# A change to a kernel

A Trainium2 kernel in raw Bass. Each change is traced through the code before it is run; then its result is given, and at the end why.

## The inputs

From the reference program:

~~~python
D_MODEL = 1024
BATCH = 1
SEQ = 2048
DEPTH = 1
CHUNK = 64
Q_BLOCK = 128
N_MEM = 256
EPS = 1e-6
ROPE_THETA = 500000.0
SB_HEADS = 8
SB_HEAD_DIM = D_MODEL // 16
SB_WIDTH = SB_HEADS * SB_HEAD_DIM
DF_HEADS = 4
DF_QK_DIM = D_MODEL // 32
DF_V_DIM = 2 * DF_QK_DIM
DF_WIDTH = DF_HEADS * DF_V_DIM
DF_ROT_DIMS = DF_QK_DIM // 4
MEM_HEADS = 4
MEM_HEAD_DIM = D_MODEL // 16
MEM_WIDTH = MEM_HEADS * MEM_HEAD_DIM
MIX_WIDTH = SB_WIDTH + DF_WIDTH + MEM_WIDTH
PROJ_SIZES = (SB_WIDTH, SB_WIDTH, SB_WIDTH, SB_WIDTH,
              2 * DF_HEADS * DF_QK_DIM, 2 * DF_HEADS * DF_QK_DIM,
              DF_WIDTH, DF_WIDTH,
              MEM_WIDTH, MEM_WIDTH)
PROJ_WIDTH = sum(PROJ_SIZES)
kernel_name = 'hymba_stickbreak_diffattn_memxattn_block'
_drawn_inputs = setup_inputs
def setup_inputs(seed: int = 0) -> dict:
    key = jax.random.key(seed)
    ks = jax.random.split(key, 12)
    f32 = jnp.float32
    x = jax.random.normal(ks[0], (BATCH, SEQ, D_MODEL), f32)
    mem = jax.random.normal(ks[1], (BATCH, N_MEM, D_MODEL), f32)
    offset = jax.random.randint(ks[2], (BATCH, 1), 0, 4096, dtype=jnp.int32)
    positions = (offset + jnp.arange(SEQ, dtype=jnp.int32)[None, :]).astype(jnp.int32)
    w_in = jax.random.normal(ks[3], (DEPTH, D_MODEL, PROJ_WIDTH), f32) * D_MODEL ** -0.5
    w_mem_kv = jax.random.normal(ks[4], (DEPTH, D_MODEL, 2 * MEM_WIDTH), f32) * D_MODEL ** -0.5
    w_out = jax.random.normal(ks[5], (DEPTH, MIX_WIDTH, D_MODEL), f32) * MIX_WIDTH ** -0.5
    g_pre = 1.0 + 0.02 * jax.random.normal(ks[6], (DEPTH, D_MODEL), f32)
    g_post = 1.0 + 0.02 * jax.random.normal(ks[7], (DEPTH, D_MODEL), f32)
    g_mem = 1.0 + 0.02 * jax.random.normal(ks[8], (DEPTH, D_MODEL), f32)
    g_subln = 1.0 + 0.02 * jax.random.normal(ks[9], (DEPTH, DF_V_DIM), f32)
    df_lambda = 0.1 * jax.random.normal(ks[10], (DEPTH, 4, DF_QK_DIM), f32)
    return {'x': x, 'mem': mem, 'positions': positions, 'w_in': w_in, 'w_mem_kv': w_mem_kv,
            'w_out': w_out, 'g_pre': g_pre, 'g_post': g_post, 'g_mem': g_mem,
            'g_subln': g_subln, 'df_lambda': df_lambda}
def setup_inputs(seed=0):
    import zlib
    import numpy as np
    out = dict(_drawn_inputs(seed))
    spreads = {}
    factors = {'g_post': 4.056, 'g_mem': 8.0, 'g_subln': 5.688, 'df_lambda': 4.744}
    for name, (base, spread) in spreads.items():
        noise = np.random.default_rng([zlib.crc32(name.encode()), seed]).standard_normal(out[name].shape)
        drawn = base * np.exp(spread * noise) if base else spread * noise
        out[name] = __import__('jax').numpy.asarray(drawn.astype(out[name].dtype))
    for name, factor in factors.items():
        out[name] = (out[name] * factor).astype(out[name].dtype)
    return out
~~~

## The kernel

This version passes the check below. Parts that the changes do not touch are left out, as marked.

~~~python
from contextlib import ExitStack
import math
import numpy as np
import concourse.bass as bass
from concourse import mybir
F32 = mybir.dt.float32
F32R = mybir.dt.float32r
BF16 = mybir.dt.bfloat16
I32 = mybir.dt.int32
ACT = mybir.ActivationFunctionType
ALU = mybir.AluOpType
AXX = mybir.AxisListType.X
P = 128
D = 1024
S = 2048
DC = D // P
SB = S // P
TQ = 512
NT = S // TQ
NMEM = 256
EPS = 1e-6
HD = 64
SB_H, DF_H, M_H = 8, 4, 4
DQ = 32
V_W = (SB_H + DF_H) * HD
WIDE, NARROW = 256, 128
N_V, N_G = V_W // WIDE, D // WIDE
C_SB = N_V + N_G
C_MK = C_SB + SB_H
C_X = C_MK + 4
NEG = -1e30
Z_MAX = 44.0
THETA = 500000.0
LAMBDA_INIT = 0.8 - 0.6 * math.exp(-0.3 * 0)
SB_STEPS = [(t, kb, max(0, kb - 4 * t)) for t in range(NT) for kb in range(4 * t + 4)]
N_ST = len(SB_STEPS)
SB_LAST = {t: max(i for i, s in enumerate(SB_STEPS) if s[0] == t) for t in range(NT)}
Z_BANK = (0, 1, 2, 3, 6)
SB_LEAD = 5
SB_PROJECT = ((0, 3, 14), (1, 0, 25), (1, 1, 32), (1, 2, 39))
SB_SPLIT = 18
SB_MULS = [i for i, s in enumerate(SB_STEPS) if s[1] > 0]
X_ITEMS = [(kind, k, n) for kind, k in (("m", 0), ("d", 0), ("d", 1), ("m", 1), ("d", 2), ("d", 3)) for n in range(NT)]
N_X = len(X_ITEMS) // NT
X_SLOT = (-1, -1, 0, 1, 3, 4, 5, 6, 7, 8, 9, 10, 12, 13, 14, 15, 17, 18, 19, 20, 22, 23, 24, 25)
X_BANK = (7, 5)
X_PAIRED = 6
X_AT = {s: [e for e in range(len(X_ITEMS)) if X_SLOT[e] == s] for s in range(-3, 40)}
X_D = [e for e, item in enumerate(X_ITEMS) if item[0] == "d"]
X_M = [e for e, item in enumerate(X_ITEMS) if item[0] == "m"]
X_SPLIT = {X_SLOT[NT * k + NT - 1]: k + 1 for k in range(N_X - 1)}
N_MT = (M_H // 2) * SB
N_SL = DF_H * SB // 2
UNITS = 6
GROUPS = (4, 4, 3, 3, 3)
GROUP_AT = tuple(sum(GROUPS[:g]) for g in range(len(GROUPS)))
N_GR = len(GROUPS)
PAIR = (SB + 1) * P
KEYS = 8 * P
def df_pair(s):
    k = s % (SB // 2)
    return s // (SB // 2), SB - 1 - k, k
def df_units(s):
    h, big, small = df_pair(s)
    return ([(big, first, first, keys, m) for m in range(2) for first, keys in ((0, KEYS), (KEYS, (big + 1) * P - KEYS))]
            + [(small, (big + 1) * P, 0, (small + 1) * P, m) for m in range(2)])
def df_blocks(s, g):
    h, big, small = df_pair(s)
    every = [(0, big, kb) for kb in range(big + 1)] + [(1, small, kb) for kb in range(small + 1)]
    return every[GROUP_AT[g]:GROUP_AT[g] + GROUPS[g]]
EVAC_ACT = (0, 2, 4)
def evacs(G, on_act):
    return sum((g % N_GR in EVAC_ACT) == on_act for g in range(G))
OUT_ROWS = [row for k in range(SB // 2) for row in (SB - 1 - k, k)]
WO_SLOT = {5 + 3 * k: k for k in range(DC)}
def build(nc, x, mem, positions, w_wide, w_narrow, w_out, g_pre, g_post, g_mem, g_subln,
          df_lambda, const_sq, const_col, out):
    ctx = ExitStack()
    with ctx:
        def sb(name, shape, dt, stack=ctx):
            return stack.enter_context(nc.sbuf_tensor(name, shape, dt))
        def sem(name):
            return ctx.enter_context(nc.semaphore(name))
        def dram(name, shape):
            return nc.dram_tensor(name, shape, F32, kind="Internal").ap()
        v_scr = dram("v_scr", (SB_H + DF_H, S, HD))
        gate_scr = dram("gate_scr", (S, D))
        y_scr = dram("y_scr", (S, D))
        rot_scr = dram("rot_scr", (2, P, S))
        qk_scr = dram("qk_scr", (DF_H, 2, P, S))
        ident = sb("ident", [P, P], F32)
# ... lines 92 to 101 left out
        with ExitStack() as a:
            p2 = sb("p2", [P, 2, PAIR], F32, a)
            at = sb("at", [P, 3, TQ], F32, a)
            osb = sb("osb", [P, 2, 4, HD], F32, a)
            osq = sb("osq", [P, 4, HD], F32, a)
# ... lines 107 to 113 left out
        ps = ctx.enter_context(nc.psum_tensor("ps", [P, 8, 512], F32))
# ... lines 115 to 128 left out
                sb_s = sb("sb_s", [P, S], F32R, a)
# ... lines 130 to 161 left out
        def w_hi(cols, dc):
            return w_hl[:, dc * cols:(dc + 1) * cols]
        def w_lo(cols, dc):
            return w_hl[:, (DC + dc) * cols:(DC + dc + 1) * cols]
        def raw(cols, dc):
            return w_raw[:, dc * cols:(dc + 1) * cols]
        spare = w_hl[:, 2 * DC * NARROW:].rearrange("p (a u n) -> p a u n", a=2, u=2)
        hi_tmp, lo_tmp = spare[:, 0], spare[:, 1]
        X_SUM, X_SRC = 4, 5
        psf = ps[:].rearrange("p b n -> p (b n)")
        def m_col(k, i):
            return small[:, 8 + 8 * k + 2 * (i % 4):10 + 8 * k + 2 * (i % 4)]
        def m_values(k):
            return ps[:, 2 * ((k + 1) % 2), NMEM:NMEM + 2 * HD]
        def df_ps(j):
            return psf[:, (j % 3) * KEYS:(j % 3 + 1) * KEYS]
        def df_stat(s, k, n=1):
            return small[:, 128 + 20 * (s % 3) + k:128 + 20 * (s % 3) + k + n]
        def df_rc(b):
            return small[:, 192 + 4 * (b % 3):196 + 4 * (b % 3)]
        def df_tmp(k, n):
            return small[:, 208 + k:208 + k + n]
        cos_sin = (w_raw[:, DC * NARROW:].rearrange("p (a n) -> p a n", a=2), cs_odd)
        def norm_col(k, t):
            return small[:, 8 + 8 * k + 2 * (t % 4):9 + 8 * k + 2 * (t % 4)]
        def col(k, u, n=1):
            return small[:, 8 + 8 * k + 4 * u:8 + 8 * k + 4 * u + n]
# ... lines 189 to 195 left out
        pos_in, trig_ch, trig_val, trig_out = sem("pos_in"), sem("trig_ch"), sem("trig_val"), sem("trig_out")
        sp_ps, sp_act, sp_dve = sem("sp_ps"), sem("sp_act"), sem("sp_dve")
        sb_z, sb_e, sb_ln, sb_sp, sb_hi, sb_lo, sb_cum, sb_w, sb_o, sb_acc, sb_ch = (
            sem("sb_" + n) for n in ("z", "e", "ln", "sp", "hi", "lo", "cum", "w", "o", "acc", "ch"))
# ... lines 200 to 231 left out
        def _(sp):
# ... lines 233 to 239 left out
            def load_x(t):
                if t >= 4:
                    sp.wait_ge(h_rows, t - 3)
                sp.dma_start(xb[:, t % 4, :], x[t * P:(t + 1) * P, :]).then_inc(x_in[t % 4], 16)
            def store_v(c, b):
                sp.wait_ge(vg_ok, 8 * c + 8 + b + 1)
                for r in range(2):
                    sp.dma_start(v_rows[4 * c:4 * c + 4, :, 2 * b + r, :].rearrange("h p d -> p h d"),
                                 ring[:, b % 2, r * WIDE:(r + 1) * WIDE].rearrange("p (h d) -> p h d", h=4)
                                 ).then_inc(vg_out[b % 2], 16)
# ... lines 250 to 271 left out
            def store_gates(c):
                for b in range(8):
                    sp.wait_ge(vg_ok, c * 8 + (N_V * 8 + 8 + b + 1))
                    for r in range(2):
                        s = (2 * b + r) * P
                        sp.dma_start(gate_scr[s:s + P, bass.ts(c, WIDE)],
                                     ring[:, b % 2, r * WIDE:(r + 1) * WIDE]).then_inc(vg_out[b % 2], 16)
            with sp.Fori(0, N_G - 1) as c:
                sp.wait_ge(w_lo_ok, c * DC + (N_V + 1) * DC)
                sp.dma_start(w_raw[:], w_wide[c + (N_V + 1)]).then_inc(w_raw_in, 16)
                store_gates(c)
            sp.wait_ge(w_lo_ok, C_SB * DC)
            sp.dma_start(w_raw_n, w_narrow[0]).then_inc(w_raw_in, 16)
            sp.wait_ge(trig_val, 2)
# ... lines 286 to 291 left out
            def load_v(h, first, end):
                sp.dma_start(v1[:, first:end, 0:HD], v_rows[h][:, first:end, :]).then_inc(sb_v[first > 0], 16)
            def stick(h, more):
                sp.wait_ge(w_lo_ok, h * DC + (C_SB + 1) * DC)
                sp.dma_start(w_raw_n, w_narrow[h + 1]).then_inc(w_raw_in, 16)
                for t in range(NT):
                    if t == NT - 1 and more:
                        sp.wait_ge(sb_o, h * N_ST + (1 + SB_STEPS.index((NT - 1, 4, 0))))
                        load_v(h + 1, 0, 4)
                        sp.wait_ge(sb_o, h * N_ST + (1 + N_ST))
                        load_v(h + 1, 4, SB)
                    sp.wait_ge(sb_acc, 1 + h * N_ST + (SB_LAST[t] + 1))
                    sp.dma_start(y_rows[t][:, :, bass.ts(h, HD)], acc[:, t % 2]).then_inc(sb_yout[t % 2], 16)
# ... lines 305 to 314 left out
            for c in range(C_MK, C_X + 1):
                sp.wait_ge(w_lo_ok, (c + 1) * DC)
                sp.dma_start(w_raw_n, w_narrow[c + 1 - C_SB]).then_inc(w_raw_in, 16)
            def load_cos_sin(f):
                if f >= 2:
                    sp.wait_ge(df_t1, f - 1)
                    sp.wait_ge(df_t2, f - 1)
                n = X_ITEMS[X_D[f]][2]
                for q in range(2):
                    sp.dma_start(cos_sin[f % 2][:, q, :], rot_scr[q, :, n * TQ:(n + 1) * TQ]).then_inc(df_cs[f % 2], 16)
            def store_qk(f):
                _, h, n = X_ITEMS[X_D[f]]
                cols = slice(n * TQ, (n + 1) * TQ)
                sp.wait_ge(df_hi, f + 1)
                sp.dma_start(qk_scr[h, 0, :, cols], hi_tmp[:, f % 2, :].bitcast(F32)).then_inc(qk_out[f % 2], 16)
                sp.wait_ge(df_lo, f + 1)
                sp.dma_start(qk_scr[h, 1, :, cols], lo_tmp[:, f % 2, :].bitcast(F32)).then_inc(qk_out[f % 2], 16)
            def load_qk(h):
                u, half = h % 2, S // 2
                for part, dst, row, first in ((0, df_k, 2 * DQ, 0), (0, df_q, 0, half), (1, df_k, 2 * DQ, half), (2, df_q, 0, 0)):
                    cols = slice(first, first + half)
                    for r, hl in enumerate((0, 1, 0) if dst is df_k else (0, 0, 1)):
                        sp.dma_start(dst[u][r * DQ:(r + 1) * DQ, :, cols].bitcast(F32),
                                     qk_scr[h, hl, row:row + 2 * DQ, cols].rearrange("(m p) s -> p m s", m=2)
                                     ).then_inc(df_in[u][part], 16)
            def load_df_v(h):
                dst = v2[:] if h % 2 else v1[:, :, 0:HD]
                sp.dma_start(dst, v_rows[h + SB_H]).then_inc(df_v[h % 2], 16)
            for f in range(2):
                load_cos_sin(f)
            for slot in range(N_MT + 4):
                if slot - 1 in X_SPLIT and X_SPLIT[slot - 1] + 1 < N_X:
                    k = X_SPLIT[slot - 1] + 1
                    sp.wait_ge(w_lo_ok, (C_X + k) * DC)
                    sp.dma_start(w_raw_n, w_narrow[C_X + k - C_SB]).then_inc(w_raw_in, 16)
                i = slot - 3
                if 0 <= i < N_MT:
# ... lines 352 to 361 left out
                if slot == X_SLOT[-1] + 3:
                    for u in range(2):
                        sp.wait_ge(qk_out[u], 32 * NT // 2)
                    sp.wait_ge(x_pj, len(X_ITEMS))
                    load_qk(0)
# ... lines 367 to 372 left out
            def load_wo(k):
                if k >= 2:
                    sp.wait_ge(wo_lo_ok, k - 1)
                sp.dma_start(w_raw[:, (k % 2) * D:(k % 2 + 1) * D], w_out[k * P:(k + 1) * P, :]).then_inc(wo_in[k % 2], 16)
            def load_y(i):
                row, first = OUT_ROWS[i], (DF_H - 1) * SB // 4
                if i == 0:
                    for q in range(2):
                        sp.wait_ge(sb_yout[q], 1 + 16 * SB_H * NT // 2)
                        sp.wait_ge(m_yout[q], 16 * N_MT // 2)
                    sp.wait_ge(df_yout[1], 64 * first // 2)
                    sp.wait_ge(df_z, (DF_H - 1) * 8 * UNITS)
                if i < 4:
                    sp.wait_ge(df_yout[0], 64 * (first // 2 + 1))
                sp.dma_start(gb[:, i % 4, :], gate_scr[row * P:(row + 1) * P, :]).then_inc(o_in[i % 4], 16)
                sp.dma_start(yb[:, i % 4, :], y_scr[row * P:(row + 1) * P, :]).then_inc(o_in[i % 4], 16)
# ... lines 389 to 414 left out
            def load_xr(i):
                if i >= 2:
                    sp.wait_ge(o_fin, i - 1)
                sp.dma_start(xr[:, i % 2, :], x[OUT_ROWS[i] * P:(OUT_ROWS[i] + 1) * P, :]).then_inc(o_xr[i % 2], 16)
            def store(i):
                sp.wait_ge(o_fin, i + 1)
                sp.dma_start(out[OUT_ROWS[i] * P:(OUT_ROWS[i] + 1) * P, :], ob[:, i % 2, :]).then_inc(o_out[i % 2], 16)
# ... lines 422 to 435 left out
        def _(pe):
            pe.wait_ge(const_ok, 6)
            def transposes(t):
                pe.wait_ge(h_rows, t + 1)
                for dc in range(DC):
                    if dc % 4 == 0 and t >= 2:
                        pe.wait_ge(ht_lo_ok, 2 * (t - 2) + dc // 4 + 1)
                    mm = pe.transpose(ps[:, 2 * (t % 2) + dc // 4, (dc % 4) * P:(dc % 4 + 1) * P],
                                      hb[:, t % 3, dc * P:(dc + 1) * P], ident[:])
                mm.then_inc(ht_ps, 1)
# ... lines 446 to 467 left out
            with pe.Fori(1, N_V + N_G) as c:
                for b in range(8):
# ... lines 470 to 481 left out
                    mm.then_inc(vg_ps, 1)
            def project(c, n, bank, done, part=None):
                for dc in range(DC) if part is None else range(2 * part, 2 * part + 2):
                    if n == 0:
                        pe.wait_ge(w_lo_ok, c * DC + (dc + 1))
                    cols = slice(n * TQ, (n + 1) * TQ)
                    pe.matmul(ps[:, bank, :], w_hi(NARROW, dc), ht_hi[:, dc, cols], start=(dc == 0), stop=False)
                    pe.matmul(ps[:, bank, :], w_hi(NARROW, dc), ht_lo[:, dc, cols], start=False, stop=False)
                    mm = pe.matmul(ps[:, bank, :], w_lo(NARROW, dc), ht_hi[:, dc, cols], start=False, stop=(dc == DC - 1))
                    if n == NT - 1 and dc < DC - 1:
                        mm.then_inc(w_free, 1)
                if part in (None, 3):
                    mm.then_inc(done, 1)
            def sb_scores(h, i):
                t, kb, j0 = SB_STEPS[i % N_ST]
                if kb == 0:
                    n = i // N_ST * NT + t + 1
                    pe.wait_ge(sp_act, h * 12 + 3 * n)
                    pe.wait_ge(sp_dve, h * 8 + 2 * n)
                if i >= 5:
                    pe.wait_ge(sb_w, h * N_ST + (i - 4))
                z = ps[:, Z_BANK[i % 5], j0 * P:TQ]
                cols = slice(t * TQ + j0 * P, (t + 1) * TQ)
                diag = kb >= 4 * t
                pe.matmul(z, sb_s[:, kb * P:(kb + 1) * P], sb_ma[:, cols], start=True, stop=False)
                mm = pe.matmul(z, sb_s[:, kb * P:(kb + 1) * P], sb_mb[:, cols], start=False, stop=True)
                if diag:
                    mm = pe.matmul(ps[:, Z_BANK[i % 5], j0 * P:(j0 + 1) * P], ident_b[:], sb_mask[:], start=False, stop=True,
                                   skip_group_check=True)
                mm.then_inc(sb_z, 1)
            def sb_sums(h, i):
                j0 = SB_STEPS[i % N_ST][2]
                pe.wait_ge(sb_lo, h * N_ST + (i + 1))
                for part in (sp_hi, ring_r):
                    mm = pe.matmul(ps[:, Z_BANK[i % 5], j0 * P:TQ], negtri[:], part[:, i % 4, j0 * P:TQ], start=False, stop=True,
                                   skip_group_check=True)
                mm.then_inc(sb_cum, 1)
            def sb_values(h, i):
                t, kb, j0 = SB_STEPS[i % N_ST]
                if i % N_ST == 0:
                    pe.wait_ge(sb_v[0], h * 16 + (16 * (i // N_ST) + 16))
                if i == SB_STEPS.index((1, 4, 0)):
                    pe.wait_ge(sb_v[1], h * 16 + 16)
                pe.wait_ge(sb_acc, 1 + h * N_ST + max(0, i - 1))
                pe.wait_ge(sb_w, h * N_ST + (i + 1))
                for j in range(j0, 4):
                    mm = pe.matmul(ps[:, 4 + i % 2, j * (HD + 1):(j + 1) * (HD + 1)], ring[:, 4 + i % 2, j * P:(j + 1) * P],
                                   v1[:, kb, :], start=True, stop=True)
                mm.then_inc(sb_o, 1)
            pe.wait_ge(vg_ok, 8 * (N_V + N_G + 1))
            def sb_slot(h, i, more):
                for ahead, n, at in SB_PROJECT:
                    if at <= i < at + 4 and (more or not ahead):
                        if i == at:
                            k = ahead * NT + n
                            pe.wait_ge(sp_act, h * 12 + 3 * k)
                            pe.wait_ge(sp_dve, h * 8 + 2 * k)
                        project(h + (C_SB + ahead), n, 7, sp_ps, i - at)
                if more or i < N_ST:
                    sb_scores(h, i)
                if 3 <= i and (more or i < N_ST + 3):
                    sb_sums(h, i - 3)
                if 4 <= i and (more or i < N_ST + 4):
                    sb_values(h, i - 4)
            for n in range(2):
                if n:
                    pe.wait_ge(sp_act, 3)
                    pe.wait_ge(sp_dve, 2)
                project(C_SB, n, 7, sp_ps)
            pe.wait_ge(sb_zero, 1)
            for i in range(SB_LEAD):
                if i == 0:
                    pe.wait_ge(sp_act, 6)
                    pe.wait_ge(sp_dve, 4)
                if i < 4:
                    project(C_SB, 2, 7, sp_ps, i)
                sb_slot(0, i, True)
            with pe.Fori(0, SB_H - 1) as h:
                for i in range(SB_LEAD, SB_LEAD + N_ST):
                    sb_slot(h, i, True)
            for i in range(SB_LEAD, SB_LEAD + N_ST):
                sb_slot(SB_H - 1, i, False)
            for b in range(2):
                pe.wait_ge(mm_h, b + 1)
                for dc in range(DC):
                    if dc % 4 == 0 and b == 1:
                        pe.wait_ge(mm_lo, dc // 4 + 1)
                    mm = pe.transpose(ps[:, dc // 4, (dc % 4) * P:(dc % 4 + 1) * P], mem_h[:, dc * P:(dc + 1) * P], ident[:])
                mm.then_inc(mm_ps, 1)
            pe.wait_ge(mm_lo, 4)
            for k in range(4):
                if k >= 2:
                    pe.wait_ge(mm_ka, k - 1)
                    pe.wait_ge(mm_kd, 2)
                for dc in range(DC):
                    pe.wait_ge(w_lo_ok, (C_MK + k) * DC + dc + 1)
                    for b in range(2 if k >= 2 else 1):
                        first, end = dc == 0, dc == DC - 1
                        if k < 2:
                            dst, rows = ps[:, 2 + k, 0:NMEM], slice(0, NMEM)
                            pe.matmul(dst, w_hi(NARROW, dc), mt_hi[:, dc, rows], start=first, stop=False)
                            pe.matmul(dst, w_hi(NARROW, dc), mt_lo[:, dc, rows], start=False, stop=False)
                            mm = pe.matmul(dst, w_lo(NARROW, dc), mt_hi[:, dc, rows], start=False, stop=end)
                        else:
                            dst, rows = ps[:, 2 * k + b, 0:P], slice(b * P, (b + 1) * P)
                            pe.matmul(dst, mt_hi[:, dc, rows], w_hi(NARROW, dc), start=first, stop=False)
                            pe.matmul(dst, mt_hi[:, dc, rows], w_lo(NARROW, dc), start=False, stop=False)
                            mm = pe.matmul(dst, mt_lo[:, dc, rows], w_hi(NARROW, dc), start=False, stop=end)
                    if dc < DC - 1:
                        mm.then_inc(w_free, 1)
                mm.then_inc(mm_kv, 1)
            def x_project(e):
                if e >= 2:
                    differential = sum(x <= e - 2 for x in X_D)
                    if e - 2 in X_D:
                        pe.wait_ge(df_x, differential)
                    else:
                        pe.wait_ge(m_qlo, e - 1 - differential)
                project(C_X + e // NT, X_ITEMS[e][2], X_BANK[e % 2], x_pj)
            def x_exchange(f):
                pe.wait_ge(df_t2, f)
                pe.wait_ge(df_x, f + 1)
                pe.matmul(ps[:, X_PAIRED, :], rotperm[:], ring[:, X_SRC, :], start=True, stop=True).then_inc(df_px, 1)
            pe.wait_ge(mm_kd, 2)
            pe.wait_ge(mm_ka, 4)
            for e in X_AT[-1]:
# ... lines 608 to 645 left out
            def df_scores(s, j):
# ... lines 647 to 650 left out
                U = s * UNITS + j
# ... lines 652 to 669 left out
            def wait_evac(G):
                if G % N_GR in EVAC_ACT:
                    pe.wait_ge(df_at_a, evacs(G + 1, True))
                else:
                    pe.wait_ge(df_at_d, evacs(G + 1, False))
            def df_turn(s, g):
                if not 0 <= s < N_SL:
                    return
                G = s * N_GR + g
# ... lines 679 to 689 left out
            def df_values(G):
# ... lines 691 to 699 left out
                for n, (r, row, kb) in enumerate(df_blocks(s, g)):
                    o0 = (2 * (s % 2) + r) * P
                    v = v2[:, kb, :] if h % 2 else v1[:, kb, 0:HD]
                    mm = pe.matmul(ps[0:HD, 7, o0:o0 + P], v, at[:, G % 3, n * P:(n + 1) * P], start=(kb == 0), stop=(kb == row))
                mm.then_inc(df_o, 1)
            def df_turn_back(s):
                if s % 2 or not 0 <= s < N_SL:
                    return
                b = s // 2
                pe.wait_ge(df_oc, b + 1)
                wait_evac((2 * b + 3) * N_GR - 1 if 2 * b + 3 <= N_SL else N_SL * N_GR - 1)
                for r4 in range(4):
                    mm = pe.transpose(ps[:, 6, r4 * HD:(r4 + 1) * HD], ots[:, r4 * P:(r4 + 1) * P], ident[0:HD, 0:HD])
                mm.then_inc(df_ot, 1)
# ... lines 714 to 731 left out
            def out_transposes(i):
                u = i % 2
                pe.wait_ge(o_yg, i + 1)
                for dc in range(DC):
                    if dc % 4 == 0 and i >= 2:
                        pe.wait_ge(o_tlo, 2 * (i - 2) + dc // 4 + 1)
                    mm = pe.transpose(ps[:, 2 * u + dc // 4, (dc % 4) * P:(dc % 4 + 1) * P],
                                      yb[:, i % 4, dc * P:(dc + 1) * P], ident[:])
                mm.then_inc(o_tps, 1)
            def out_products(i):
                u = i % 2
                pe.wait_ge(o_tlo, 2 * i + 2)
                for g in range(2):
                    if i >= 2:
                        pe.wait_ge(o_n, 2 * (i - 2) + g + 1)
                    dst, cols = ps[:, 4 + 2 * u + g, :], slice(g * 512, (g + 1) * 512)
                    for dc in range(DC):
                        pe.matmul(dst, yt_hi[:, u, dc, :], wo_hi[:, dc, cols], start=(dc == 0), stop=False)
                        pe.matmul(dst, yt_hi[:, u, dc, :], wo_lo[:, dc, cols], start=False, stop=False)
                        mm = pe.matmul(dst, yt_lo[:, u, dc, :], wo_hi[:, dc, cols], start=False, stop=(dc == DC - 1))
                    mm.then_inc(o_ps, 1)
# ... lines 753 to 761 left out
        def _(act):
            act.preload_act_table_set("natural_log_exp_and_others")
            def split_hi(c, cols, dc, free, whole=False):
                if dc == 0:
                    act.wait_ge(w_raw_in, c * 16 + 16)
                if free is not None:
                    done, value = free
                    if dc < DC - 1 and not whole:
                        act.wait_ge(w_free, c * (DC - 1) + (dc + 1 - (DC - 1)))
                    else:
                        act.wait_ge(done, value)
                nc.scalar.activation(w_hi(cols, dc), raw(cols, dc), ACT.Copy).then_inc(w_hi_ok, 1)
            def rsqrt_of(var, ln, y0, var_ok, n, ln_ok, y0_ok):
                act.wait_ge(var_ok, n)
                nc.scalar.activation(ln, var, ACT.Ln).then_inc(ln_ok, 1)
                act.wait_ge(ln_ok, n)
                nc.scalar.activation(y0, ln, ACT.Exp, scale=-0.5).then_inc(y0_ok, 1)
            def norm_square(t):
                act.wait_ge(x_in[t % 4], 16 * (t // 4) + 16)
                if t >= 3:
                    act.wait_ge(ht_ps, 1 + t - 2)
                nc.scalar.activation(hb[:, t % 3, :], xb[:, t % 4, :], ACT.Square, accum_out=norm_col(0, t)).then_inc(x_sq, 1)
            def norm_hi(t):
                act.wait_ge(ht_ps, 1 + t + 1)
                for g in range(2):
                    nc.scalar.activation(ht_hi[:, 4 * g:4 * g + 4, t * P:(t + 1) * P],
                                         ps[:, 2 * (t % 2) + g, :].rearrange("p (c s) -> p c s", c=4), ACT.Copy).then_inc(ht_hi_ok, 1)
            def values_out(c, b):
                act.wait_ge(vg_out[b % 2], 1 + 128 * c + 32 * (b // 2))
                act.wait_ge(vg_ps, 8 * c + b + 1)
                nc.scalar.activation(ring[:, b % 2, :], ps[:, b if c else 4 + b % 4, :], ACT.Copy).then_inc(vg_ok, 1)
# ... lines 793 to 808 left out
            def vg_last(c):
                return (vg_ps, c * 8)
# ... lines 811 to 824 left out
            def gates(c, cols):
                for b in range(8):
                    if b == 7:
                        for dc in range(DC):
                            split_hi(c + (N_V + 1), cols, dc, (vg_ps, c * 8 + (N_V * 8 + 8)), whole=cols == NARROW)
                    act.wait_ge(vg_ok, c * 8 + (N_V * 8 + 8 + b - 1))
                    act.wait_ge(vg_ps, c * 8 + (N_V * 8 + b + 1))
                    nc.scalar.activation(ring[:, 2 + b % 2, :], ps[:, b, :], ACT.Exp, scale=-1.0).then_inc(vg_e, 1)
            with act.Fori(0, N_G - 1) as c:
                gates(c, WIDE)
            gates(N_G - 1, NARROW)
            def sb_exp_z(h, i):
                j0 = SB_STEPS[i % N_ST][2]
                if i >= 4:
                    act.wait_ge(sb_cum, h * N_ST + (i - 3))
                act.wait_ge(sb_z, h * N_ST + (i + 1))
                nc.scalar.activation(ring[:, i % 4, j0 * P:], ps[:, Z_BANK[i % 5], j0 * P:], ACT.Exp).then_inc(sb_e, 1)
            def sb_log(h, i):
                j0 = SB_STEPS[i % N_ST][2]
                act.wait_ge(sb_e, h * N_ST + (i + 1))
                nc.scalar.activation(ring[:, i % 4, j0 * P:], ring[:, i % 4, j0 * P:], ACT.Ln, bias=1.0).then_inc(sb_ln, 1)
            def sb_exp_w(h, i):
                j0 = SB_STEPS[i % N_ST][2]
                if i >= 2:
                    act.wait_ge(sb_o, 1 + h * N_ST + (i - 1))
                act.wait_ge(sb_cum, h * N_ST + (i + 1))
                nc.scalar.activation(ring[:, 4 + i % 2, j0 * P:], ps[:, Z_BANK[i % 5], j0 * P:], ACT.Exp).then_inc(sb_w, 1)
            def sb_stack_hi(h, n, k):
                cols = slice(n % NT * TQ, (n % NT + 1) * TQ)
                act.wait_ge(sp_ps, h * NT + (n + 1))
                dst, src, scale = ((sb_ma[0:HD, cols], ps[0:HD, 7, :], HD ** -0.5), (sb_s[HD:P, cols], ps[HD:P, 7, :], 1.0),
                                   (sb_ma[HD:P, cols], ps[0:HD, 7, :], HD ** -0.5))[k]
                nc.scalar.activation(dst, src, ACT.Copy, scale=scale).then_inc(sp_act, 1)
            def sb_slot(h, i, more):
                if 1 <= i and (more or i <= N_ST):
                    sb_log(h, i - 1)
                if more or i < N_ST:
                    sb_exp_z(h, i)
                if 3 <= i and (more or i < N_ST + 3):
                    sb_exp_w(h, i - 3)
                for ahead, n, at in SB_PROJECT:
                    if at + 4 <= i < at + 6 and (more or not ahead):
                        for k in (0, 1) if i == at + 4 else (2,):
                            sb_stack_hi(h, ahead * NT + n, k)
                if SB_SPLIT <= i < SB_SPLIT + DC:
                    split_hi(h + (C_SB + 1), NARROW, i - SB_SPLIT, (sp_ps, h * NT + NT))
            act.wait_ge(trig_out, 32)
            for q in range(2):
                act.wait_ge(vg_out[q], 1 + 32 * 4 * (N_V + N_G))
            for n in range(2):
                for k in range(3):
                    sb_stack_hi(0, n, k)
            for i in range(SB_LEAD):
                sb_slot(0, i, True)
            for k in range(3):
                sb_stack_hi(0, 2, k)
            with act.Fori(0, SB_H - 1) as h:
                for i in range(SB_LEAD, SB_LEAD + N_ST):
                    sb_slot(h, i, True)
            for i in range(SB_LEAD, SB_LEAD + N_ST):
                sb_slot(SB_H - 1, i, False)
            for b in range(2):
                act.wait_ge(mm_in, 32 + 16 * b)
                if b:
                    act.wait_ge(mm_ps, 1)
                nc.scalar.activation(mem_h, mem_x, ACT.Square, accum_out=col(0, b)).then_inc(mm_sq, 1)
                rsqrt_of(col(1, b), col(2, b), col(3, b), mm_ch, 5 * b + 1, mm_ln, mm_y0) if b == 0 else None
                if b:
                    act.wait_ge(mm_ch, 6)
                    nc.scalar.activation(col(2, 1), col(1, 1), ACT.Ln).then_inc(mm_ln, 1)
                    act.wait_ge(mm_ln, 2)
                    nc.scalar.activation(col(3, 1), col(2, 1), ACT.Exp, scale=-0.5).then_inc(mm_y0, 1)
                act.wait_ge(mm_ps, b + 1)
                for g in range(2):
                    nc.scalar.activation(mt_hi[:, 4 * g:4 * g + 4, b * P:(b + 1) * P],
                                         ps[:, g, :].rearrange("p (c s) -> p c s", c=4), ACT.Copy).then_inc(mm_hi, 1)
            for k in range(4):
                for dc in range(DC):
                    split_hi(C_MK + k + 1, NARROW, dc, (mm_kv, k + 1))
                act.wait_ge(mm_kv, k + 1)
                if k < 2:
                    nc.scalar.activation(km_hi[:, k, :], ps[:, 2 + k, 0:NMEM], ACT.Copy).then_inc(mm_ka, 1)
                else:
                    nc.scalar.activation(vm[:, :, (k - 2) * P:(k - 1) * P], ps[:, 2 * k:2 * k + 2, 0:P], ACT.Copy).then_inc(mm_ka, 1)
            def x_move(e):
                kind, k, n = X_ITEMS[e]
                act.wait_ge(x_pj, e + 1)
                if kind == "m":
                    if k:
                        act.wait_ge(m_s, 4 * n + 4)
                    nc.scalar.activation(qm_hi[:, n * TQ:(n + 1) * TQ], ps[:, X_BANK[e % 2], :], ACT.Copy, scale=HD ** -0.5).then_inc(m_qhi, 1)
                    return
                f = X_D.index(e)
                if f == 0:
                    act.wait_ge(df_scale, 2)
                if f:
                    act.wait_ge(df_x2, f)
                nc.scalar.activation(ring[:, X_SRC, :], ps[:, X_BANK[e % 2], :], ACT.Copy, scale=qk_scale[:]).then_inc(df_x, 1)
            def x_hi(f):
                act.wait_ge(df_x2, f + 1)
                if f >= 2:
                    act.wait_ge(qk_out[f % 2], 32 * (f // 2))
                nc.scalar.activation(hi_tmp[:, f % 2, :], ring[:, X_SUM, :], ACT.Copy).then_inc(df_hi, 1)
            for e in X_AT[-1]:
                x_move(e)
            for i in range(N_MT + 3):
# ... lines 931 to 946 left out
                if i in X_SPLIT:
                    for dc in range(DC):
                        split_hi(C_X + X_SPLIT[i], NARROW, dc, (x_pj, NT * X_SPLIT[i]))
                for e in X_AT[i]:
                    x_move(e)
# ... lines 952 to 967 left out
            def df_weigh(s, part):
                if not 0 <= s < N_SL:
                    return
                h, big, small = df_pair(s)
                first, end = ((0, KEYS), (KEYS, (big + 1) * P), ((big + 1) * P, PAIR))[part]
                act.wait_ge(df_kap, s + 1)
                x = p2[:, s % 2, first:end]
                nc.scalar.activation(x, x, ACT.Copy, scale=df_stat(s, (18, 18, 19)[part])).then_inc(df_p2s, 1)
            def df_evac(s, g):
                if not 0 <= s < N_SL:
                    return
                G = s * N_GR + g
                w = GROUPS[g] * P
                act.wait_ge(df_t, G + 1)
                if G >= 3:
                    act.wait_ge(df_o, G - 2)
                nc.scalar.activation(at[:, G % 3, 0:w], ps[:, 6, 0:w], ACT.Copy).then_inc(df_at_a, 1)
            def df_take(s):
                if s % 2 or not 0 <= s < N_SL:
                    return
                b = s // 2
                act.wait_ge(df_o, 2 * N_GR * (b + 1))
                if b:
                    act.wait_ge(df_ot, b)
                nc.scalar.activation(ots[:], ps[0:HD, 7, :], ACT.Copy).then_inc(df_oc, 1)
            def df_square(s):
                if s % 2 or not 0 <= s < N_SL:
                    return
                b = s // 2
                act.wait_ge(df_ob, b + 1)
                if b:
                    act.wait_ge(df_ss, b)
                nc.scalar.activation(osq[:], osb[:, b % 2], ACT.Square).then_inc(df_sq, 1)
            def df_root(s):
                if s % 2 or not 0 <= s < N_SL:
                    return
                rsqrt_of(df_tmp(4, 4), df_tmp(8, 4), df_tmp(12, 4), df_var, s // 2 + 1, df_ln, df_y0)
# ... lines 1005 to 1027 left out
            def out_hi(i):
                u = i % 2
                act.wait_ge(o_tps, i + 1)
                if i >= 2:
                    act.wait_ge(o_ps, 2 * (i - 2) + 2)
                for g in range(2):
                    nc.scalar.activation(yt_hi[:, u, 4 * g:4 * g + 4, :],
                                         ps[:, 2 * u + g, :].rearrange("p (c s) -> p c s", c=4), ACT.Copy).then_inc(o_thi, 1)
            def out_square(i):
                u = i % 2
                if i >= 2:
                    act.wait_ge(o_out[u], 16 * (i // 2))
                    act.wait_ge(o_fin, i - 1)
                for g in range(2):
                    act.wait_ge(o_ps, 2 * i + g + 1)
                    nc.scalar.activation(ob[:, u, g * 512:(g + 1) * 512], ps[:, 4 + 2 * u + g, :], ACT.Square,
                                         accum_out=col(g, u)).then_inc(o_sq, 1)
                rsqrt_of(col(2, u), col(3, u), col(4, u), o_var, i + 1, o_ln, o_y0)
# ... lines 1046 to 1052 left out
        def _(dve):
            def split_lo(c, cols, dc):
                dve.wait_ge(w_hi_ok, c * DC + (dc + 1))
                nc.vector.tensor_tensor(w_lo(cols, dc), raw(cols, dc), w_hi(cols, dc).bitcast(F32), ALU.subtract).then_inc(w_lo_ok, 1)
            def newton(var, y0, tmp, y, chain, n):
                nc.vector.tensor_tensor(tmp, y0, y0, ALU.mult).then_inc(chain, 1)
                dve.wait_ge(chain, n + 1)
                nc.vector.tensor_tensor(tmp, tmp, var, ALU.mult).then_inc(chain, 1)
                dve.wait_ge(chain, n + 2)
                nc.vector.tensor_scalar(tmp, tmp, -0.5, 1.5, ALU.mult, ALU.add).then_inc(chain, 1)
                dve.wait_ge(chain, n + 3)
                nc.vector.tensor_tensor(y, tmp, y0, ALU.mult).then_inc(chain, 1)
                dve.wait_ge(chain, n + 4)
# ... lines 1066 to 1078 left out
            def norm_var(t):
                dve.wait_ge(x_sq, t + 1)
                nc.vector.tensor_scalar(norm_col(1, t), norm_col(0, t), 1.0 / D, EPS, ALU.mult, ALU.add).then_inc(x_var, 1)
            def norm_rows(t):
                dve.wait_ge(x_y0, t + 1)
                newton(norm_col(1, t), norm_col(3, t), norm_col(4, t), norm_col(5, t), x_nr, t * 4)
                nc.vector.scalar_tensor_tensor(out=hb[:, t % 3, :], in0=xb[:, t % 4, :], scalar=norm_col(5, t), in1=gpre_b[:],
                                               op0=ALU.mult, op1=ALU.mult).then_inc(h_rows, 1)
            def norm_lo(t):
                for g in range(2):
                    dve.wait_ge(ht_hi_ok, t * 2 + (g + 1))
                    rows = (slice(None), slice(4 * g, 4 * g + 4), slice(t * P, (t + 1) * P))
                    nc.vector.tensor_tensor(ht_lo[rows], ps[:, 2 * (t % 2) + g, :].rearrange("p (c s) -> p c s", c=4),
                                            ht_hi[rows].bitcast(F32), ALU.subtract).then_inc(ht_lo_ok, 1)
# ... lines 1093 to 1141 left out
                    e = ring[:, 2 + b % 2, :]
                    dve.wait_ge(vg_e, c * 8 + (b + 1))
                    nc.vector.tensor_scalar(e, e, 1.0, None, ALU.add).then_inc(vg_ch, 1)
                    dve.wait_ge(vg_ch, c * 16 + (2 * b + 1))
                    nc.vector.reciprocal(e, e).then_inc(vg_ch, 1)
                    dve.wait_ge(vg_out[b % 2], 1 + c * 128 + (128 * N_V + 32 * (b // 2)))
                    dve.wait_ge(vg_ch, c * 16 + (2 * b + 2))
                    nc.vector.tensor_tensor(ring[:, b % 2, :], ps[:, b, :], e, ALU.mult).then_inc(vg_ok, 1)
            with dve.Fori(0, N_G - 1) as c:
                gates(c, WIDE)
            gates(N_G - 1, NARROW)
            def sb_softplus(h, i):
                j0 = SB_STEPS[i % N_ST][2]
                dve.wait_ge(sb_ln, h * N_ST + (i + 1))
                sp_ = ring[:, i % 4, j0 * P:]
                nc.vector.scalar_tensor_tensor(out=sp_, in0=sp_, scalar=Z_MAX, in1=ps[:, Z_BANK[i % 5], j0 * P:],
                                               op0=ALU.min, op1=ALU.max).then_inc(sb_sp, 1)
                dve.wait_ge(sb_sp, h * N_ST + (i + 1))
                nc.vector.tensor_copy(sp_hi[:, i % 4, j0 * P:], sp_).then_inc(sb_hi, 1)
            def sb_add(h, i):
                t, kb, j0 = SB_STEPS[i]
                o = ps[:, 4 + i % 2, 0:4 * (HD + 1)].rearrange("p (j d) -> p j d", j=4)[:, j0:, :]
                a = acc[:, t % 2, j0:, :]
                dve.wait_ge(sb_o, 1 + h * N_ST + (i + 1))
                if kb == 0:
                    dve.wait_ge(sb_yout[t % 2], 1 + h * 32 + (16 if t >= 2 else 0))
                    nc.vector.tensor_copy(a, o[:, :, 0:HD]).then_inc(sb_acc, 1)
                    return
                dve.wait_ge(sb_acc, 1 + h * N_ST + i)
                nc.vector.scalar_tensor_tensor(out=a, in0=o[:, :, HD:HD + 1].broadcast_to((P, 4 - j0, HD)), scalar=-1.0, in1=a,
                                               op0=ALU.add, op1=ALU.mult).then_inc(sb_ch, 1)
                dve.wait_ge(sb_ch, h * len(SB_MULS) + (5 + SB_MULS.index(i)))
                nc.vector.tensor_tensor(a, o[:, :, 0:HD], a, ALU.subtract).then_inc(sb_acc, 1)
            def sb_stack_lo(h, n, k):
                cols = slice(n % NT * TQ, (n % NT + 1) * TQ)
                dve.wait_ge(sp_act, h * 12 + (3 * n + 3))
                if k == 0:
                    nc.vector.scalar_tensor_tensor(out=sb_mb[HD:P, cols], in0=ps[0:HD, 7, :], scalar=HD ** -0.5,
                                                   in1=sb_ma[0:HD, cols].bitcast(F32), op0=ALU.mult, op1=ALU.subtract).then_inc(sp_dve, 1)
                if k == 1:
                    nc.vector.tensor_tensor(sb_s[0:HD, cols], ps[HD:P, 7, :], sb_s[HD:P, cols].bitcast(F32),
                                            ALU.subtract).then_inc(sp_dve, 1)
            def sb_slot(h, i, more):
                if i >= 5:
                    sb_add(h, i - 5)
                if 1 <= i and (more or i <= N_ST):
                    sb_softplus(h, i - 1)
                for ahead, n, at in SB_PROJECT:
                    if at + 5 <= i < at + 7 and (more or not ahead):
                        sb_stack_lo(h, ahead * NT + n, i - at - 5)
                    if i == at + 5 == SB_LEAD + N_ST - 1 and more:
                        sb_stack_lo(h, ahead * NT + n, 1)
                if SB_SPLIT < i <= SB_SPLIT + DC:
                    split_lo(h + (C_SB + 1), NARROW, i - SB_SPLIT - 1)
            dve.wait_ge(trig_out, 32)
            nc.vector.memset(sb_mb[0:HD, :].bitcast(F32), 0.0).then_inc(sb_zero, 1)
            for n in range(2):
                for k in range(2):
                    sb_stack_lo(0, n, k)
            for i in range(SB_LEAD):
                sb_slot(0, i, True)
            for k in range(2):
                sb_stack_lo(0, 2, k)
            with dve.Fori(0, SB_H - 1) as h:
                for i in range(SB_LEAD, SB_LEAD + N_ST):
                    sb_slot(h, i, True)
            for i in range(SB_LEAD, SB_LEAD + N_ST):
                sb_slot(SB_H - 1, i, False)
            for b in range(2):
                dve.wait_ge(mm_sq, b + 1)
                nc.vector.tensor_scalar(col(1, b), col(0, b), 1.0 / D, EPS, ALU.mult, ALU.add).then_inc(mm_ch, 1)
                dve.wait_ge(mm_y0, b + 1)
                newton(col(1, b), col(3, b), col(4, b), col(5, b), mm_ch, 5 * b + 1)
                nc.vector.scalar_tensor_tensor(out=mem_h, in0=mem_x, scalar=col(5, b), in1=mem_g,
                                               op0=ALU.mult, op1=ALU.mult).then_inc(mm_h, 1)
                for g in range(2):
                    dve.wait_ge(mm_hi, 2 * b + g + 1)
                    rows = (slice(None), slice(4 * g, 4 * g + 4), slice(b * P, (b + 1) * P))
                    nc.vector.tensor_tensor(mt_lo[rows], ps[:, g, :].rearrange("p (c s) -> p c s", c=4),
                                            mt_hi[rows].bitcast(F32), ALU.subtract).then_inc(mm_lo, 1)
            for k in range(4):
                for dc in range(DC):
                    split_lo(C_MK + k + 1, NARROW, dc)
                if k < 2:
                    dve.wait_ge(mm_ka, k + 1)
                    nc.vector.tensor_tensor(km_lo[:, k, :], ps[:, 2 + k, 0:NMEM], km_hi[:, k, :].bitcast(F32), ALU.subtract).then_inc(mm_kd, 1)
            def x_lo(e):
                _, k, n = X_ITEMS[e]
                g = k * NT + n
                cols = slice(n * TQ, (n + 1) * TQ)
                dve.wait_ge(m_qhi, g + 1)
                nc.vector.scalar_tensor_tensor(out=qm_lo[:, cols], in0=ps[:, X_BANK[e % 2], :], scalar=HD ** -0.5,
                                               in1=qm_hi[:, cols].bitcast(F32), op0=ALU.mult, op1=ALU.subtract).then_inc(m_qlo, 1)
            def x_cosine(f):
                dve.wait_ge(df_x, f + 1)
                dve.wait_ge(df_cs[f % 2], 32 * (f // 2 + 1))
                if f:
                    dve.wait_ge(df_hi, f)
                    dve.wait_ge(df_lo, f)
                nc.vector.tensor_tensor(ring[:, X_SUM, :], ring[:, X_SRC, :], cos_sin[f % 2][:, 0, :], ALU.mult).then_inc(df_t1, 1)
            def x_rotate(f):
                dve.wait_ge(df_px, f + 1)
                dve.wait_ge(df_t1, f + 1)
                nc.vector.tensor_tensor(ring[:, X_SRC, :], ps[:, X_PAIRED, :], cos_sin[f % 2][:, 1, :], ALU.mult).then_inc(df_t2, 1)
                dve.wait_ge(df_t2, f + 1)
                nc.vector.tensor_tensor(ring[:, X_SUM, :], ring[:, X_SUM, :], ring[:, X_SRC, :], ALU.add).then_inc(df_x2, 1)
            for e in X_AT[-1]:
                x_lo(e)
            for i in range(N_MT + 3):
                if i < N_MT:
                    dve.wait_ge(m_s, i + 1)
                    nc.vector.tensor_reduce(m_col(0, i), ps[:, 2 * (i % 2):2 * (i % 2) + 2, 0:NMEM], AXX, ALU.max).then_inc(m_mx, 1)
                    dve.wait_ge(m_mx, i + 1)
# ... lines 1255 to 1277 left out
            def df_min(s, j):
                if s >= N_SL:
                    return
                row, _, first, keys, m = df_units(s)[j]
                if s >= 3 and j == 0:
                    dve.wait_ge(df_p2s, 3 * (s - 2))
                dve.wait_ge(df_z, s * UNITS + j + 1)
                least = nc.vector.tensor_reduce(df_stat(s, (0, 2, 0, 2, 6, 6)[j] + m), df_ps(j)[:, 0:keys], AXX, ALU.min)
                least.then_inc(df_mn if j >= 4 else df_b, 1)
                if j in (1, 3):
                    dve.wait_ge(df_b, 4 * s + j + 1)
                    nc.vector.tensor_tensor(df_stat(s, 4 + m), df_stat(s, m), df_stat(s, 2 + m), ALU.min).then_inc(df_mn, 1)
# ... lines 1290 to 1304 left out
            def df_evac(s, g):
                if not 0 <= s < N_SL:
                    return
                G = s * N_GR + g
                w = GROUPS[g] * P
                dve.wait_ge(df_t, G + 1)
                if G >= 3:
                    dve.wait_ge(df_o, G - 2)
                nc.vector.tensor_copy(at[:, G % 3, 0:w], ps[:, 6, 0:w]).then_inc(df_at_d, 1)
            def df_rows(s):
                if s % 2 or not 0 <= s < N_SL:
                    return
                b = s // 2
                dve.wait_ge(df_ot, b + 1)
                if b >= 2:
                    dve.wait_ge(df_sq, b - 1)
                nc.vector.tensor_copy(osb[:, b % 2], ps[:, 6, 0:4 * HD].rearrange("p (j d) -> p j d", j=4)).then_inc(df_ob, 1)
# ... lines 1322 to 1372 left out
            def out_gate(i):
                dve.wait_ge(o_in[i % 4], 32 * (i // 4 + 1))
                nc.vector.tensor_tensor(yb[:, i % 4, :], yb[:, i % 4, :], gb[:, i % 4, :], ALU.mult).then_inc(o_yg, 1)
            def out_lo(i):
                u = i % 2
                for g in range(2):
                    dve.wait_ge(o_thi, 2 * i + g + 1)
                    nc.vector.tensor_tensor(yt_lo[:, u, 4 * g:4 * g + 4, :], ps[:, 2 * u + g, :].rearrange("p (c s) -> p c s", c=4),
                                            yt_hi[:, u, 4 * g:4 * g + 4, :].bitcast(F32), ALU.subtract).then_inc(o_tlo, 1)
# ... lines 1382 to 1435 left out
def kernel(x, mem, positions, w_in, w_mem_kv, w_out, g_pre, g_post, g_mem, g_subln, df_lambda):
    import concourse.bacc as bacc
    from concourse.bass_utils import run_bass_kernel_spmd
    def tiled(cols):
        return np.ascontiguousarray(cols.reshape(DC, P, -1).transpose(1, 0, 2).reshape(P, -1))
    w = np.asarray(w_in)[0]
    names = ("sb_q", "sb_k", "sb_v", "sb_g", "df_q", "df_k", "df_v", "df_g", "m_q", "m_g")
    sizes = (512, 512, 512, 512, 256, 256, 256, 256, 256, 256)
    part, at = {}, 0
    for name, n in zip(names, sizes):
        part[name] = w[:, at:at + n]
        at += n
    wide = np.concatenate([part[n] for n in ("sb_v", "df_v", "sb_g", "df_g", "m_g")], axis=1)
    wide = np.stack([tiled(wide[:, c * WIDE:(c + 1) * WIDE]) for c in range(N_V + N_G)])
    kv = np.asarray(w_mem_kv)[0]
    def head(q, k, h):
        return np.concatenate([part[q][:, h * HD:(h + 1) * HD], part[k][:, h * HD:(h + 1) * HD]], axis=1)
# ... lines 1453 to 1481 left out
    args = [nc.dram_tensor(n, a.shape, mybir.dt.from_np(a.dtype), kind="ExternalInput").ap() for n, a in arrays.items()]
    args.append(nc.dram_tensor("out_y", (S, D), F32, kind="ExternalOutput").ap())
# ... lines 1484 to 1487 left out
~~~

## The check

Each version is built for the chip and then run in the instruction-level simulator with its race detector on. The run must end, and the outputs must be finite and agree with the reference within bounds. A version can fail by a data race, a semaphore race, a deadlock, NaN or inf, wrong values, a read of memory that it has not written, or a refusal by the build. The simulator fills memory that was never written with NaN and refuses most reads of bytes that still belong to an earlier tile.

## Change 1, to the kernel above

~~~diff
--- before.py
+++ after.py
@@ -37,8 +37,8 @@
 SB_LAST = {t: max(i for i, s in enumerate(SB_STEPS) if s[0] == t) for t in range(NT)}
 Z_BANK = (0, 1, 2, 3, 6)
 SB_LEAD = 5
-SB_PROJECT = ((0, 3, 14), (1, 0, 25), (1, 1, 32), (1, 2, 39))
-SB_SPLIT = 18
+SB_PROJECT = ((0, 2, 3), (0, 3, 13), (1, 0, 24), (1, 1, 34), (1, 2, 43))
+SB_SPLIT = 16
 SB_MULS = [i for i, s in enumerate(SB_STEPS) if s[1] > 0]
 X_ITEMS = [(kind, k, n) for kind, k in (("m", 0), ("d", 0), ("d", 1), ("m", 1), ("d", 2), ("d", 3)) for n in range(NT)]
 N_X = len(X_ITEMS) // NT
@@ -550,11 +550,6 @@
                 project(C_SB, n, 7, sp_ps)
             pe.wait_ge(sb_zero, 1)
             for i in range(SB_LEAD):
-                if i == 0:
-                    pe.wait_ge(sp_act, 6)
-                    pe.wait_ge(sp_dve, 4)
-                if i < 4:
-                    project(C_SB, 2, 7, sp_ps, i)
                 sb_slot(0, i, True)
             with pe.Fori(0, SB_H - 1) as h:
                 for i in range(SB_LEAD, SB_LEAD + N_ST):
@@ -876,8 +871,6 @@
                     sb_stack_hi(0, n, k)
             for i in range(SB_LEAD):
                 sb_slot(0, i, True)
-            for k in range(3):
-                sb_stack_hi(0, 2, k)
             with act.Fori(0, SB_H - 1) as h:
                 for i in range(SB_LEAD, SB_LEAD + N_ST):
                     sb_slot(h, i, True)
@@ -1189,8 +1182,6 @@
                 for ahead, n, at in SB_PROJECT:
                     if at + 5 <= i < at + 7 and (more or not ahead):
                         sb_stack_lo(h, ahead * NT + n, i - at - 5)
-                    if i == at + 5 == SB_LEAD + N_ST - 1 and more:
-                        sb_stack_lo(h, ahead * NT + n, 1)
                 if SB_SPLIT < i <= SB_SPLIT + DC:
                     split_lo(h + (C_SB + 1), NARROW, i - SB_SPLIT - 1)
             dve.wait_ge(trig_out, 32)
@@ -1200,8 +1191,6 @@
                     sb_stack_lo(0, n, k)
             for i in range(SB_LEAD):
                 sb_slot(0, i, True)
-            for k in range(2):
-                sb_stack_lo(0, 2, k)
             with dve.Fori(0, SB_H - 1) as h:
                 for i in range(SB_LEAD, SB_LEAD + N_ST):
                     sb_slot(h, i, True)
~~~

### Trace

1. Hunks in order.
 - Constants: `SB_PROJECT` becomes `((0, 2, 3), (0, 3, 13), (1, 0, 24), (1, 1, 34), (1, 2, 43))` and `SB_SPLIT` becomes 16. They steer PSUM bank 7, `sp_ps`, `sp_act`, `sp_dve`, `w_free`, `w_hl`, `sb_s`, `sb_ma`, `sb_mb`.
 - PE lead-in: the n=2 projection and its waits `sp_act >= 6`, `sp_dve >= 4` go.
 - ACT lead-in: three `sb_stack_hi(0, 2, k)` go.
 - DVE slot: the special case `i == at + 5 == SB_LEAD + N_ST - 1` goes.
 - DVE lead-in: two `sb_stack_lo(0, 2, k)` go.

2. Which slots run n=2? `SB_STEPS` has 4+8+12+16 = 40 entries, so the lead-in runs slots 0..4 and each head body runs 5..44. For head 0, entry (0,2,3) runs parts 0 and 1 at slots 3 and 4, then parts 2 and 3 at slots 5 and 6 of the body. For head h+1, entry (1,2,43) runs parts 0 and 1 at slots 43 and 44. The next body's slots 5 and 6 satisfy `3 <= i < 7` and run parts 2 and 3. Weight chunk `h + (C_SB + ahead)` is the same head's on both sides. Body h=6 opens head 7's projection, and the last, non-loop body finishes it because `not ahead` holds. Each part runs exactly once.

3. Does the bank 7 accumulation survive the loop edge? Part 0 carries `start=(dc == 0)` and part 3 carries `stop`. Between them scores and sums use banks 0, 1, 2, 3, 6 and values use 4 and 5. The Trainium skill's PSUM page says a starting matmul clears only its own bank's bits on the quadrants written, so bank 7's bits remain. The emitted order is also start (3,4), finish (5,6), start (43,44), finish (5,6) in the tail, so a group is open whenever it is continued.

4. Counts. `sp_ps` is 2 after the lead-in projections. Body h=0 raises it to 3 at slot 6, 4 at slot 16, 5 at slot 27, 6 at slot 37; head 1's n=2 makes it 7 at slot 6. `sb_stack_hi` waits for `h * NT + (n + 1)`: 3, 4, 5, 6, and 4+3 = 7 for h=1. These match. `sp_act` totals 6 + 7*12 + 6 = 96 against the former 9 + 84 + 3 = 96; `sp_dve` totals 4 + 56 + 4 = 64. Later absolute counts are unchanged.

5. Is n=2 stacked exactly once? ACT does k=0,1 at slot 7 and k=2 at slot 8; DVE does its two at slots 8 and 9. Entry (1,2,43) would stack at 47 and 48, outside the body, so nothing is doubled. The removed DVE special served at=39 only; with at=43 it could not match 44.

6. Is bank 7 reused only after its readers? The wait sits at `i == at`.
 - (0,2,3), slot 3 of the lead-in: `sp_act >= 6`, `sp_dve >= 4`, so the removed waits are restated here.
 - (0,3,13): 12h+9 and 8h+6, met by ACT slots 7,8 and DVE slots 8,9.
 - (1,0,24): 12h+12 and 8h+8, met by slots 17..19.
 - (1,1,34): 12h+15 and 8h+10, met by slots 28..30.
 - (1,2,43): 12h+18 and 8h+12, met by slots 38..40.
 Parts continued at slots 5 and 6 need no new wait, since bank 7 has no reader until `sp_ps` rises. ACT and DVE do not overlap there: `sb_stack_lo` waits for all three ACT increments, `3 * n + 3`.

7. Are scores fed in time? t=2 starts at step 12 and waits for 12h+9 and 8h+6. t=3 starts at 24 and waits for 12h+12. Step 40 (next head, t=0) waits for 12h+15, met by slots 28..30. Step 44 (t=1) waits for 12h+18, met by 38..40. Key blocks 8..11 are first read at step 20, after the same wait at 12. In the lead-in, step 0 needs only 3 and 2, step 4 needs 6 and 4. No read sees unwritten columns.

8. Does the earlier (1,0) overwrite keys still needed? Head h reads `sb_s[:, 0:512]` for the last time at steps 24..27 (t=3, kb 0..3). The projection's part 3 now ends at slot 27, and in `sb_slot` it comes before `sb_scores(h, 27)`. So `sp_ps >= 4h+5` alone no longer proves that step 27's read is done. ACT slot 28, however, issues `sb_exp_z(h, 28)` first, with `act.wait_ge(sb_z, h * N_ST + (i + 1))`, that is 40h+29. The increment is attached to step 28's matmul, and the Trainium skill's TensorE page says matmuls complete in program order, so step 27 has finished. Only afterwards does `sb_stack_hi` write `sb_s[HD:P, 0:512]`; DVE's half follows through `sp_act`. Ordered, by a different wait than the obvious one.

9. Other column overwrites.
 - (1,1): columns 512:1024 are last read at steps 28..31; ACT writes at slot 38 after `sb_z >= 40h+39`.
 - n=2: columns 1024:1536 are last read by the previous head at steps 32..35 and written at slot 7 after `sb_z >= 40h+8`. Its t=2 query columns were last read at step 23.
 - n=3: columns 1536:2048 are last read at steps 36..39, written at slot 17.
 DVE's write to `sb_mb` follows `sp_act` in every case.

10. Does the split at 16 overwrite weights in use? The n=3 projection runs dc pairs at slots 13..16 and gives `w_free` for dc 0..6. For c = h+C_SB+1, `split_hi` waits for (c-1)*7+dc+1, so dc 0 at slot 16 needs PE slot 13. dc 7, at slot 23, waits for `sp_ps >= 4h+4`, given at slot 16. n=2, now at slots 3..6, precedes n=3 on PE, so those increments cover it. `w_free` sits on the third product, which reads `w_lo`, so `split_lo` is covered too.

11. Are new weights ready for (1,0)? DVE splits at slots 17..24. PE slot 24 waits for dc 0 and 1, slot 27 for dc 6 and 7. DVE slot 24 depends on ACT slots 23 and 24, which need PE work no later than slot 24. ACT's split also needs `w_raw_in`; `stick` loads the next raw chunk at its start on `w_lo_ok`, met by slot 24 of the previous head.

12. Could the moved waits form a cycle? PE slot 12 needs DVE slot 9, which needs ACT slot 9, which needs scores and sums of PE slot 9. Scores 9 needs `sb_w` of step 4, from ACT slot 7; that slot's stack needs PE slot 6. Every arrow goes to an earlier PE slot. Slots 13, 24, 34 and 43 have gaps of at least three. In the lead-in, the first six stacks need only `sp_ps` 1 and 2, given before slot 0. Closed.

13. `ht_hi` and `ht_lo` must live until slot 6 of head 7; n=3 and the later x projections read them afterwards anyway. The softplus remainder's producer behind `sb_lo` is left out, but no changed line touches it.

14. Nothing found stays open. The riskiest new access is ACT's write of `sb_s[HD:P, 0:512]` at slot 28, closed by the `sb_z` wait inside `sb_exp_z(h, 28)`. The next is the projection split over the loop edge, closed by bank 7's exclusive use and the slot 43 and 5 arithmetic. The forecast is a pass, the residual doubt being a builder check across loop edges.

Verdict before the run: it passes the check (chance of passing: 92 in 100).

### Result

The version passed the check.

## Why change 1 passed

A near version failed with a data race:

~~~text
RaceCondition: Single-core race (core 0)
WRITE(sb_s) without proper synchronization with prior op READ(sb_s) which is PE instruction #3108, but this WRITE is only synchronized with PE instructions through #3102.
Prior Instruction I-2399 :  PE Matmult out=[dt.float32@ps_set+3072:[[4096, 128], [1, 512]]] in=[dt.float32r@sb_mb_set+1536:[[2048, 128], [1, 512]], dt.float32r@sb_s_set:[[2048, 128], [1, 128]]] start_tensor_calc=False stop_tensor_calc=True tile_size=(128, 128) tile_position=(0, 0)  update:S[sb_z]++1
[cut]
~~~

From that version to this one:

~~~diff
--- before.py
+++ after.py
@@ -38,6 +38,6 @@
 Z_BANK = (0, 1, 2, 3, 6)
 SB_LEAD = 5
-SB_PROJECT = ((0, 3, 10), (1, 0, 19), (1, 1, 28), (1, 2, 37))
-SB_SPLIT = 12
+SB_PROJECT = ((0, 2, 3), (0, 3, 13), (1, 0, 24), (1, 1, 34), (1, 2, 43))
+SB_SPLIT = 16
 SB_MULS = [i for i, s in enumerate(SB_STEPS) if s[1] > 0]
 X_ITEMS = [(kind, k, n) for kind, k in (("m", 0), ("d", 0), ("d", 1), ("m", 1), ("d", 2), ("d", 3)) for n in range(NT)]
@@ -551,9 +551,4 @@
             pe.wait_ge(sb_zero, 1)
             for i in range(SB_LEAD):
-                if i == 0:
-                    pe.wait_ge(sp_act, 6)
-                    pe.wait_ge(sp_dve, 4)
-                if i < 4:
-                    project(C_SB, 2, 7, sp_ps, i)
                 sb_slot(0, i, True)
             with pe.Fori(0, SB_H - 1) as h:
@@ -877,6 +872,4 @@
             for i in range(SB_LEAD):
                 sb_slot(0, i, True)
-            for k in range(3):
-                sb_stack_hi(0, 2, k)
             with act.Fori(0, SB_H - 1) as h:
                 for i in range(SB_LEAD, SB_LEAD + N_ST):
@@ -1190,6 +1183,4 @@
                     if at + 5 <= i < at + 7 and (more or not ahead):
                         sb_stack_lo(h, ahead * NT + n, i - at - 5)
-                    if i == at + 5 == SB_LEAD + N_ST - 1 and more:
-                        sb_stack_lo(h, ahead * NT + n, 1)
                 if SB_SPLIT < i <= SB_SPLIT + DC:
                     split_lo(h + (C_SB + 1), NARROW, i - SB_SPLIT - 1)
@@ -1201,6 +1192,4 @@
             for i in range(SB_LEAD):
                 sb_slot(0, i, True)
-            for k in range(2):
-                sb_stack_lo(0, 2, k)
             with dve.Fori(0, SB_H - 1) as h:
                 for i in range(SB_LEAD, SB_LEAD + N_ST):
~~~

The new placement is safe because ACT stacks the next head's first block at slot 24 + 4 = 28. That write hits `sb_s[HD:P, 0:512]`, whose keys head h still reads for t=3 at steps 24 to 27. Before the stack, ACT issues `sb_exp_z(h, 28)` with `act.wait_ge(sb_z, h * N_ST + (i + 1))`, 40h+29. PE matmuls complete in order (TensorE page), so all four reads are done. DVE's half follows through `sp_act`.

The near version had `(1, 0, 19)`: ACT stacked at slot 23, waiting only for 40h+24. The message's read has output offset 3072, bank 6; `sb_mb` offset 1536, t=3; `sb_s` offset 0, kb=0. That is step 24 (24 % 5 = 4, and `Z_BANK[4]` is 6), not yet awaited.

The instruction gap fits too. ACT slot 23's `sb_exp_w(h, 20)` waits for the sums of PE slot 23. After those come four value matmuls of step 19 and two score matmuls of step 24: six, as from #3102 to #3108. The message does not name the writer, but of the two printed stacks that write `sb_s` it can only be ACT's: DVE's, at slot 25, follows `sb_add(h, 20)`, which waits for the values of step 20, and PE issues those after the scores of step 24. The deciding rule comes from the code: the stack slot must not precede the last step that reads the old keys.

The trace in hindsight. The forecast was right. Step 8 decided it: it saw that `sp_ps` alone no longer proves the read of step 27 done, since part 3 at slot 27 precedes `sb_scores(h, 27)`, and it found the `sb_z` wait of 40h+29. The near version's race falls on that same region, with the wait one to four steps too early. Recounted: `sp_act` 6 + 84 + 6 = 96, `sp_dve` 4 + 56 + 4 = 64, and the gaps in step 12 are at least three. Step 13 rested on the left-out producer behind `sb_lo`. The result settles step 14's doubt about a build check on an accumulation split over the loop edge; it does not settle chip behaviour.

To carry over. When a software pipeline writes the next head's block over the current one, compare the writer's slot with the last step that reads the old block, and find which wait, on the same in-order engine, proves that step complete.
